# A change to a kernel

A Trainium2 kernel in Tile. Each change is traced through the code before it is run; then its result is given, and at the end why.

## The inputs

From the reference program:

~~~python
D_MODEL = 1024
BATCH = 1
SEQ = 1024
DEPTH = 2
DEC_BATCH = 8
DEC_SEQ = 1
PAST_LEN = 8192
PAGE_SIZE = 128
N_A_LAYERS = (DEPTH + 1) // 2
N_C_LAYERS = DEPTH // 2
A_HEADS = 4
A_DK = 128
A_DV = 128
A_KW = A_HEADS * A_DK
A_WIDTH = A_HEADS * A_DV
A_CHUNK = 32
B_WIDTH = D_MODEL - A_WIDTH
SC_WIDTH = 3
EVEN_SPLITS = (A_KW, 2 * A_KW, 2 * A_KW + A_WIDTH, 2 * A_KW + 2 * A_WIDTH,
               2 * A_KW + 2 * A_WIDTH + B_WIDTH, 2 * A_KW + 2 * A_WIDTH + 2 * B_WIDTH)
IN_EVEN = 2 * A_KW + 2 * A_WIDTH + 3 * B_WIDTH
M_INNER = 2 * D_MODEL
M_HEADDIM = 64
M_HEADS = M_INNER // M_HEADDIM
M_STATE = 128
M_GROUPS = 4
M_HPG = M_HEADS // M_GROUPS
M_CONV = 4
M_CHUNK = 64
M_GN = M_GROUPS * M_STATE
M_CONV_DIM = M_INNER + 2 * M_GN
IN_ODD = M_INNER + M_CONV_DIM + M_HEADS
D_FF = 4 * D_MODEL
EPS = 1e-6
kernel_name = 'hybrid_hgrn2_shortconv_ssd_step'
~~~

The reference program's inputs, by name, type and shape:

~~~text
x_prompt: float32 [1, 1024, 1024]
x_sample: float32 [8, 1, 1024]
c_prompt: float32 [1, 1024]
c_sample: float32 [8, 1024]
state_hgrn: float32 [1, 8, 4, 128, 128]
state_shortconv: float32 [1, 8, 2, 512]
state_ssm: float32 [1, 8, 32, 64, 128]
state_mconv: float32 [1, 8, 3, 3072]
ada_w: float32 [2, 1024, 6144]
ada_b: float32 [2, 6144]
norm_mix: float32 [2, 1024]
norm_mlp: float32 [2, 1024]
norm_final: float32 [1024]
w_in_even: float32 [1, 1024, 3584]
hgrn_lb: float32 [2, 512]
hgrn_gnorm: float32 [1, 128]
sc_w: float32 [1, 3, 512]
w_out_even: float32 [1, 1024, 1024]
w_in_odd: float32 [1, 1024, 5152]
mconv_w: float32 [1, 4, 3072]
mconv_b: float32 [1, 3072]
dt_bias: float32 [1, 32]
a_log: float32 [1, 32]
d_skip: float32 [1, 32]
m_norm: float32 [1, 2048]
w_out_odd: float32 [1, 2048, 1024]
mlp_w1: float32 [2, 1024, 4096]
mlp_w2: float32 [2, 4096, 1024]
~~~

## The kernel

This version passes the check below. Parts that the changes do not touch are left out, as marked.

~~~python
from contextlib import ExitStack
import concourse.bass as bass
import concourse.tile as tile
from concourse import mybir
from concourse._compat import with_exitstack
F32 = mybir.dt.float32
F32R = mybir.dt.float32r
BF16 = mybir.dt.bfloat16
I32 = mybir.dt.int32
AF = mybir.ActivationFunctionType
ALU = mybir.AluOpType
P = 128
D = 1024
KT = 8
T = 1024
NS = 8
TT = T + NS
EPS = 1e-6
NFF = 32
BLK = ((0, 256, 256), (256, 264, 256), (520, 512, 512), (0, 520, 512))
# ... lines 21 to 26 left out
N2, N3E, N3O, N3M = 8, 14, 6, 8
# ... lines 28 to 39 left out
def unit_order():
# ... lines 41 to 45 left out
    for l in range(2):
        if l == 1:
            o += odd_order()
        for c in range(NFF // 4):
            o += [(f"w1{l}", 4 * c + j) for j in range(4)] + [(f"w2{l}", 4 * c + j) for j in range(4)]
# ... lines 51 to 53 left out
    z = lambda i: [("o", 4 * (i % 4) + m) for m in range(4)]
    out = lambda i: [("oo", 4 * (i % 4) + m) for m in range(4)]
    o = [("dt", 0)] + bcx(0)
    for i in range(8):
        if i == 3:
            o += z(3) + out(2) + [("dt", 0)] + bcx(4)
        else:
            o += (bcx(i + 1) if i < 7 else []) + z(i) + (out(i - 1) if i else [])
    return o + out(7)
HX = TT // 2
# ... lines 64 to 73 stand in the diff
    o = []
    units = unit_order()
    for l in range(2):
        first = units.index((f"w1{l}", 0))
        o += units[:first] if l == 0 else odd_order()
        o += [(f"a{l}", j) for j in range(len(AOPS) // 2)]
        for c in range(NFF // 4):
            o += [(f"w2{l}", 4 * c + j) for j in ((2, 3, 0, 1) if c == 0 else range(4))]
    return o
class Background:
    def __init__(self):
        self.gens = []
        self.width, self.rate, self.due = 2, 1.0, 0.0
    def add(self, g, first=False):
        self.gens.insert(0 if first else len(self.gens), g)
        return g
    def step(self, g):
        if next(g, self) is self:
            self.gens.remove(g)
    def tick(self, n=1):
        self.due += n * self.rate
        while self.due >= 1.0:
# ... lines 96 to 98 left out
    def drain(self, *which):
        for g in which:
            while g in self.gens:
                self.step(g if self.width == 1 else self.gens[0])
@with_exitstack
def kernel_body(ctx: ExitStack, tc: tile.TileContext, A: dict):
    nc = tc.nc
    V, S, PE = nc.vector, nc.scalar, nc.tensor
    cst = ctx.enter_context(tc.tile_pool(name="cst", bufs=1))
    big = ctx.enter_context(tc.tile_pool(name="big", bufs=1))
    wp = ctx.enter_context(tc.tile_pool(name="wp", bufs=1))
    tp = ctx.enter_context(tc.tile_pool(name="tp", bufs=1))
    dr = ctx.enter_context(tc.tile_pool(name="dr", bufs=1, space=bass.MemoryType.DRAM))
    class Phase:
# ... lines 113 to 125 stand in the diff
    def t3(w=W2, dt=F32):
        t = ph.pool.tile([P, W2], dt, name="t3", tag="t3", bufs=ph.n3)
        return t[:, :w]
    def sm(w):
# ... lines 130 to 151 stand in the diff
    ct = cst.tile([P, KT, 32], F32, name="ct")
    dma(ct, A["cT"])
    dma(cv, A["cvec"])
    dma(cm, A["cmat"])
    def vec(name, i=0, w=1):
        o = _V[name][0]
        return cv[:, o + i:o + i + w]
    ident = cm[:, 0:128]
    cmask = cm[:, 128:256]
# ... lines 161 to 169 left out
    def new_x(dt=F32):
        return big.tile([P, KT, TT], dt, name="x", tag="x")
    x = new_x()
    table = [None]
    def act(out, in_, func, **kw):
        if func in (AF.Exp, AF.Ln):
            if table[0] != "le":
                tc.keep_in_program_order(S.preload_act_table_set("natural_log_exp_and_others"))
                table[0] = "le"
        elif func in (AF.Sigmoid, AF.Silu):
            table[0] = func
# ... lines 181 to 187 stand in the diff
            if todo:
                i, k = todo.pop(0)
                rs = [alloc(512) for _ in range(4)]
                for j, raw in enumerate(rs):
                    dma(raw, A["ada"][i + j][:, k * 512:k * 512 + 512])
                raws.append(rs)
        load()
# ... lines 195 to 205 stand in the diff
            pm = psm()
            for q in range(4):
                PE.transpose(pm[:, q * P:q * P + P], st[:, q * P:q * P + P], ident)
            i0 = 48 * l + 16 * g
            V.tensor_add(mod[:, i0:i0 + 16, :].rearrange("p (j q) b -> p j q b", q=4),
                         pm.rearrange("p (q j b) -> p j q b", q=4, j=4)[:, :, :, 0:9],
                         vec("adab", i0, 16).rearrange("p (j q) -> p j q", q=4).unsqueeze(3)
                         .broadcast_to([P, 4, 4, 9]))
            yield
    ada = [iter(())]
    def ada_steps(n):
        for _ in range(n):
            next(ada[0], None)
    def mi(l, comp):
        return l * 48 + comp * 8
    def make_amod(l, comp, nname, a=None, ks=slice(0, KT)):
        if a is None:
            a = cst.tile([P, KT, 9], F32, name="am", tag="am", bufs=2)
        i, n = mi(l, comp) + ks.start, ks.stop - ks.start
# ... lines 225 to 229 left out
    for u in unit_order():
        if u not in WIDX:
            WIDX[u] = len(WIDX)
    wpos = [0]
    units = []
    limit = [0]
    def load_unit(kind, idx):
        raw = wp.tile([P, 1024], F32, name="raw", tag="raw", bufs=2)
        dma(raw, A["W"][WIDX[(kind, idx)]])
# ... lines 239 to 260 stand in the diff
            r[q] = t3(512)
            V.tensor_add(r[q], *((a11, a21) if q == 7 else (a12, s2)))
        return r.pop(q)
    def prep(kind, idx):
        pool, sfx, n = wp, "", 3
        if ph.extra_w:
            ph.nw += 1
            if ph.nw % (3 + ph.extra_w) < ph.extra_w:
                pool, sfx, n = ph.pool, "x", ph.extra_w
        if (kind[:2], idx) == ("w2", NFF - 1):
            t = big.tile([P, 4160], F32R, name="wx", tag="hB", bufs=2)
            hi, lo = t[:, 0:1024], t[:, 1024:2048]
            raw = load_unit(kind, idx)
            S.copy(hi, raw)
            V.tensor_sub(lo, raw, hi.bitcast(F32))
            return hi, lo
# ... lines 277 to 284 stand in the diff
            return hi, lo
        raw = load_unit(kind, idx)
        S.copy(hi, raw)
        V.tensor_sub(lo, raw, hi.bitcast(F32))
        return hi, lo
    def need(kind, idx):
# ... lines 291 to 297 stand in the diff
        return u
    def mm3(pt, trip, first=True, last=True):
        n = len(trip)
        for i, (wh, wl, xh, xl) in enumerate(trip):
            PE.matmul(pt, wh, xh, start=first and i == 0, stop=False)
            PE.matmul(pt, wh, xl, start=False, stop=False)
            PE.matmul(pt, wl, xh, start=False, stop=last and i == n - 1)
    def new_h(hf, tag=None):
        n = HALF_N[hf]
        tag = tag or ("hA", "hB")[hf]
        hh = big.tile([P, KT, n], F32R, name="hh", tag=tag, bufs=2, padded_shape=[P, KT, 520])
        hl = big.tile([P, KT, n], F32R, name="hl", tag=tag, bufs=2, padded_shape=[P, KT, 520])
# ... lines 310 to 315 left out
    def h_trip(unit, b, ks=range(KT)):
        hi, lo = unit
        return [(hi[:, k * P:k * P + P], lo[:, k * P:k * P + P]) + hsl(k, b) for k in ks]
    def gemm_h(unit, b):
        pt = pg()[:, :BLK[b][1]]
        mm3(pt, h_trip(unit, b))
        return pt
    def rms(sq, n):
        out = []
        for o, w in ((0, n),) if n <= 512 else ((0, 256), (256, n - 256)):
            pt = psm()
            PE.matmul(pt[:, :w], ones, sq[:, o:o + w], start=True, stop=True)
            out.append((o, w, pt))
        return out
    def newton(pts, n, cnt, l=None):
        l = t2(n) if l is None else l
        v = t2(n)
# ... lines 333 to 336 left out
        q = t2(n)
        S.activation(q, l, AF.Square)
        V.tensor_mul(q, q, v)
        V.scalar_tensor_tensor(l, q, 3.0, l, op0=ALU.subtract, op1=ALU.mult)
        return l
    class Norm:
        def __init__(self, b):
            self.b, self.acc, self.prev = b, None, None
        def add(self, m):
            s, n, _ = BLK[self.b]
            if self.acc is None:
                self.acc = t2(n)
                S.activation(self.acc, x[:, m, s:s + n], AF.Square)
            else:
                q = t2(n)
                S.activation(q, x[:, m, s:s + n], AF.Square)
                V.tensor_add(self.acc, self.acc, q)
        def rstd(self, r=None):
            s, n, _ = BLK[self.b]
            return newton(rms(self.acc, n), n, D, r)
        def finish(self, am, shi):
            for _ in self.finish_gen(am, shi):
                pass
        def finish_gen(self, am, shi, r=None):
            s, n, npr = BLK[self.b]
            if r is None:
# ... lines 363 to 365 left out
            for k in range(KT):
                q = t2(npr)
                V.scalar_tensor_tensor(q, x[:, k, s:s + npr], am[:, k, 0:1], r[:, :npr], op0=ALU.mult, op1=ALU.mult)
                hs = hh[:, k, o:o + npr]
                S.activation(hs, q, AF.Identity, bias=mod[:, shi + k, 0:1])
                V.scalar_tensor_tensor(hl[:, k, o:o + npr], q, mod[:, shi + k, 0:1], hs.bitcast(F32),
# ... lines 372 to 374 left out
            if npr < n:
                q = sm(64).rearrange("p (k b) -> p k b", b=NS)
                V.tensor_mul(q, x[:, :, 512:520], r[:, npr:n].unsqueeze(1).broadcast_to([P, KT, NS]))
                V.tensor_mul(q, q, am[:, :, 1:9])
                V.tensor_add(q, q, mod[:, shi:shi + 8, 1:9])
                hs = hh[:, :, o + npr:o + n]
                S.copy(hs, q)
                V.tensor_sub(hl[:, :, o + npr:o + n], q, hs.bitcast(F32))
    class Resid:
        def __init__(self, gi):
            self.gi = gi
            self.acc = tp.tile([P, KT, NS], F32, name="racc", tag="racc", bufs=2)
            V.memset(self.acc, 0.0)
        def add(self, m, b, pt):
            s, n, npr = BLK[b]
            V.scalar_tensor_tensor(x[:, m, s:s + npr], pt[:, :npr], mod[:, self.gi + m, 0:1], x[:, m, s:s + npr],
                                   op0=ALU.mult, op1=ALU.add)
            if npr < n:
                V.tensor_add(self.acc[:, m, :], pt[:, npr:n], self.acc[:, m, :])
        def fin_sample(self, m):
            V.tensor_mul(self.acc[:, m, :], self.acc[:, m, :], mod[:, self.gi + m, 1:9])
            V.tensor_add(x[:, m, 512:520], x[:, m, 512:520], self.acc[:, m, :])
    def out_tile(ws, srcs, res, m, b):
        n = BLK[b][1]
        pt = pg()
        mm3(pt[:, :n], [w + s(b) for w, s in zip(ws, srcs)])
        res.add(m, b, pt[:, :n])
    def out_seq(ws, srcs, res):
        seq = [(m, b) for m in range(KT) for b in range(3)]
        seq[:6] = [(0, 0), (0, 1), (1, 0), (1, 1), (0, 2), (1, 2)]
        for i, (m, b) in enumerate(seq):
            out_tile(ws(m), srcs, res, m, b)
            if i % 2:
                bg.tick()
    def late(nm, gen):
        for m in range(KT):
# ... lines 411 to 416 stand in the diff
            nm = Norm(g) if last(g) else None
            for m in range(KT):
                for b in GRP[g]:
                    out_tile(ws(m), srcs, res, m, b)
                if 1 in GRP[g]:
                    res.fin_sample(m)
                if nm and g not in lazy:
                    nm.add(m)
                if g != 0 or m == 1:
                    bg.tick()
            if nm:
                gen = last(g)(nm)
                hgen[g] = bg.add(late(nm, gen) if g in lazy else gen)
    def rows(units):
        return lambda m: [(hi[:, m * P:m * P + P], lo[:, m * P:m * P + P]) for hi, lo in units]
# ... lines 432 to 434 left out
    FW = 1040
    def new_ff():
        return (ph.pool.tile([P, FW], F32R, name="ffh", tag="ffh", bufs=ph.nff),
                ph.pool.tile([P, FW], F32R, name="ffl", tag="ffl", bufs=ph.nff))
    def ff_src(ff):
        return lambda b: (ff[0][:, BLK[b][0]:BLK[b][0] + BLK[b][1]], ff[1][:, BLK[b][0]:BLK[b][0] + BLK[b][1]])
    def split_to(hi, lo, src):
        S.copy(hi, src)
        V.tensor_sub(lo, src, hi.bitcast(F32))
    M = {}
    xd = dr.tile([P, KT, TT], F32, name="xd")
    def spill(b):
        s, n, _ = BLK[b]
        for k in range(0, KT, 2):
            dma_aux(xd[:, k:k + 2, s:s + n], x[:, k:k + 2, s:s + n])
    def mlp_norm(nm, am, shi, r=None):
        b = nm.b
        s, n, npr = BLK[b]
        if b == 3:
            M["B1"] = [big.tile([P, KT, HX], F32R, name="hh", tag="hA", bufs=2, padded_shape=[P, KT, 520])
                       for _ in range(2)]
        if r is None:
            r = nm.rstd()
            yield
        if npr < n:
            q = x[:, :, 512:520]
            V.tensor_mul(q, q, r[:, npr:n].unsqueeze(1).broadcast_to([P, KT, NS]))
            V.tensor_mul(q, q, am[:, :, 1:9])
            V.tensor_add(q, q, mod[:, shi:shi + 8, 1:9])
        for k in range(KT):
# ... lines 465 to 467 left out
            if b == 3:
                split_to(M["B1"][0][:, k], M["B1"][1][:, k], x[:, k, 0:HX])
            if k % 2:
                yield
    def mlp_sums():
        hs = lambda k, i: x[:, k, i * HX:i * HX + HX]
        Q = [big.tile([P, KT, HX], F32R, name="hh", tag="hB", bufs=2, padded_shape=[P, KT, 520]) for _ in range(2)]
        R = [ph.pool.tile([P, KT, HX], F32R, name="hr", tag="hr", bufs=2, padded_shape=[P, KT, 520]) for _ in range(2)]
        B1 = M["B1"]
        M["Q"], M["R"] = Q, R
        M[1] = [(B1[0][:, k], B1[1][:, k]) for k in range(4)]
        M[2] = [(B1[0][:, 4 + k], B1[1][:, 4 + k]) for k in range(4)]
        M[3] = [(Q[0][:, k], Q[1][:, k]) for k in range(4)]
        M[7] = [(Q[0][:, 4 + k], Q[1][:, 4 + k]) for k in range(4)]
        M[5] = [(R[0][:, k], R[1][:, k]) for k in range(4)]
        M[6] = [(R[0][:, 4 + k], R[1][:, 4 + k]) for k in range(4)]
        yield
        h2 = lambda k, i: x[:, k:k + 2, i * HX:i * HX + HX]
        o2 = lambda t, k: (t[0][:, k:k + 2], t[1][:, k:k + 2])
        for k in (0, 2):
            V.tensor_sub(h2(k, 1), h2(4 + k, 1), h2(k, 1))
            V.tensor_add(h2(k, 0), h2(k, 0), h2(k, 1))
            split_to(*o2(R, 4 + k), h2(k, 0))
            yield
# ... lines 492 to 497 stand in the diff
            split_to(*o2(R, k), h2(4 + k, 1))
            yield
        ts = [t2(HX) for _ in range(4)]
        for k in range(4):
            V.tensor_sub(ts[k], hs(k, 0), hs(4 + k, 0))
        yield
        X = M["X"] = new_x(F32R)
        M[4] = [(X[:, k, 0:HX], X[:, k, HX:TT]) for k in range(4)]
        for k in range(4):
# ... lines 507 to 513 stand in the diff
        v2 = lambda a: a.rearrange("p (a t) -> p a t", a=2)
        saved, keep, U = {}, {}, {}
        stage = [0]
        def ff_out(m, half, src, sign):
            r = src
            S.activation(r, r, AF.Relu, scale=sign)
            S.activation(r, r, AF.Square)
            if stage[0] is None:
                hi, lo = t2(HX, F32R), t2(HX, F32R)
                split_to(hi, lo, r)
                for i, a in enumerate((hi, lo)):
                    dma_aux(fd[m][:, i, half * HX:half * HX + HX], a)
            else:
                k = 4 + stage[0] % 4
                stage[0] += 1
                hi, lo = (M["X"][:, k, i * HX:i * HX + HX] for i in range(2))
                split_to(hi, lo, r)
                dma_aux(fd[m][:, :, half * HX:half * HX + HX], v2(M["X"][:, k]))
        def product(w, q, pt):
            o, (hi, lo) = w
            for hb in range(2):
                c = slice(hb * HX // 2, (hb + 1) * HX // 2)
                mm3(pt[:, hb, 0:HX // 2], [(hi[:, o + k * P:o + k * P + P], lo[:, o + k * P:o + k * P + P],
                                            M[q][k][0][:, c], M[q][k][1][:, c]) for k in range(4)])
        def load_ff(c):
# ... lines 539 to 553 stand in the diff
            if i == 0:
                stage[0] = None
                bg.drain(hgen.pop(3, None))
                sums = bg.add(mlp_sums())
# ... lines 558 to 569 stand in the diff
            pt = pd()
# ... lines 571 to 614 stand in the diff
                    ws = quads({j: need(f"w2{l}", 4 * c + j)})
                    for m in (2 * j, 2 * j + 1):
                        for b in range(3):
                            out_tile(ws(m), srcs, res, m, b)
                            bg.tick()
            else:
                out_last(quads([need(f"w2{l}", 4 * c + j) for j in range(4)]), srcs, res, lorder, last)
    lbt = cst.tile([P, 4], F32, name="lbt")
    lbo = cst.tile([P, 4], F32, name="lbo")
# ... lines 624 to 642 left out
    def hgrn_gen(h, hf, st, carry, ff):
# ... lines 644 to 646 left out
        f = st.pop("f")
        V.tensor_scalar(f, f, lbo[:, h:h + 1], lbt[:, h:h + 1], op0=ALU.mult, op1=ALU.add)
        k = t3(n)
# ... lines 650 to 656 left out
        V.tensor_tensor_scan(B, scanm, B, 0.0, op0=ALU.mult, op1=ALU.add)
# ... lines 658 to 665 left out
        o = t3(n)
        dm = o[:, :512]
        V.tensor_sub(v8(dm), B8, B8[:, :, 31:32].broadcast_to([P, 8, 64]))
        kd = t3(512)
        act(kd, dm, AF.Exp, scale=-1.0)
        ge = t3(512)
# ... lines 672 to 674 left out
        xx = t3(512)
# ... lines 676 to 680 left out
        q = st.pop("q")
        q4 = v4(q[:, :512])
        if hf == 0:
            qs = sm(8)
            V.tensor_copy(qs, q[:, 512:520])
# ... lines 686 to 691 left out
        at = k[:, :512]
# ... lines 693 to 695 left out
        pa = psm()
# ... lines 697 to 700 left out
        px = psm()
        for sb in range(4):
            PE.matmul(px[0:64, sb * 64:sb * 64 + 64], x4[:, sb, 0:64], x4[:, sb, 64:P], start=True, stop=True)
        S.copy(at4[0:64, :, 64:P], px[0:64, 0:256].rearrange("p (a t) -> p a t", t=64))
        yield
        while "v" not in st:
            yield
        vt = st.pop("v")
        pt = psm()
        for sb in range(4):
            PE.transpose(pt[:, sb * P:sb * P + P], vt[:, sb * P:sb * P + P], ident)
        if hf == 0:
            vd = dr.tile([NS, P], F32, name="vd", tag="vd", bufs=2)
            dma(vd.rearrange("b p -> p b"), vt[:, 512:520])
        vn = vt[:, :512]
        S.copy(vn, pt)
        pt = psm()
# ... lines 718 to 720 left out
        S.copy(kn, pt)
        yield
        pd = psm()
        for sb in range(4):
            PE.matmul(pd[:, sb * P:sb * P + P], kn[:, sb * P:sb * P + P], vn[:, sb * P:sb * P + P],
                      start=True, stop=True)
        Ss = []
        Sh = t3(512)
        yield
        for sb in range(4):
            Ss.append(carry.get("S"))
            Sn = Sh[:, sb * P:sb * P + P]
            if Ss[-1] is None:
                V.tensor_copy(Sn, pd[:, 0:P])
            else:
                V.scalar_tensor_tensor(Sn, Ss[-1], dec[:, sb:sb + 1], pd[:, sb * P:sb * P + P],
# ... lines 737 to 740 left out
        if hf == 0:
            vb = [t2(512), t2(512)]
# ... lines 743 to 745 left out
        po = psm()
        for sb in range(4):
            c = slice(sb * P, sb * P + P)
            PE.matmul(po[:, c], vn[:, c], at[:, c], start=True, stop=Ss[sb] is None)
            if Ss[sb] is not None:
                PE.matmul(po[:, c], Ss[sb], B[:, c], start=False, stop=True)
        S.copy(o[:, :512], po)
        yield
        if hf == 0:
            stts = []
            for qq in range(2):
                stt = t2(512)
# ... lines 758 to 764 left out
                stts.append(stt)
                yield
            pq = psm()
            for b in range(NS):
                PE.matmul(pq[:, b:b + 1], stts[b // 4][:, (b % 4) * P:(b % 4) * P + P], qs[:, b:b + 1],
# ... lines 770 to 772 left out
            S.copy(o[:, 512:520], pq[:, 0:8])
        while "g" not in st:
            yield
        g = st.pop("g")
        t0 = 520 * hf
        sq = t2(n)
# ... lines 779 to 784 left out
        V.scalar_tensor_tensor(r, r, gnh, g, op0=ALU.mult, op1=ALU.mult)
        yield
        split_to(ff[0][:, t0:t0 + n], ff[1][:, t0:t0 + n], r)
    def head(h, ff):
        carry = {}
        gens = []
        for hf in range(2):
            st = {}
            if hf and h == 0:
                bg.drain(hgen.pop(2))
            def evac(name, func):
                st["new" + name] = t3(HALF_N[hf])
                def ev(b, o, n, pt):
                    d = st["new" + name][:, o:o + n]
                    if func is None:
                        S.copy(d, pt)
# ... lines 801 to 804 left out
                    if b != 0:
                        st[name] = st.pop("new" + name)
                return ev
            def run(name, kind_idx, func):
                u = need(*kind_idx)
                unit_gemm(u, HALF_BLKS[hf], evac(name, func))
            if h == 0 and hf == 0:
                us = [need("e", h), need("e", 4 + h)]
                evs = [evac("q", None), evac("f", AF.Sigmoid)]
                pts = [(i, b, pg()[:, :BLK[b][1]]) for i in range(2) for b in range(2)]
                for ks in (range(4), range(4, KT)):
# ... lines 816 to 823 left out
            gens.append(bg.add(hgrn_gen(h, hf, st, carry, ff)))
# ... lines 825 to 827 left out
    def conv_uv(j):
        cgs = [t3(HALF_N[hf]) for hf in range(2)]
        w = lambda tap: vec("scw", tap * 4 + j)
        def ev_c(b, o, n, pt):
            S.copy(cgs[HALF[b]][:, o:o + n], pt)
        unit_gemm(need("e", 20 + j), (0, 1, 2), ev_c)
        us, outs = {}, []
        def ev_h(b, o, n, pt):
            hf = HALF[b]
            if hf not in us:
                us[hf] = t3(HALF_N[hf] + 2)
# ... lines 839 to 858 left out
            outs.append(c)
        unit_gemm(need("e", 24 + j), (0, 1, 2), ev_h)
# ... lines 861 to 868 left out
    def even_mixer(res, last):
# ... lines 870 to 877 left out
        bg.drain(*g01)
        out_seq(rows([need("eo", 0), need("eo", 1)]), [ff_src(f) for f in fa], res)
# ... lines 880 to 882 left out
        bg.drain(*g23)
        out_seq(rows([need("eo", 2), need("eo", 3)]), [ff_src(f) for f in fb], res)
        fa = [new_ff(), new_ff()]
        unit_gemm(need("e", 16), (0, 1, 2), conv_gate(c0, fa[0]))
        unit_gemm(need("e", 17), (0, 1, 2), conv_gate(c1, fa[1]))
        c0 = conv_uv(2)
        c1 = conv_uv(3)
        out_seq(rows([need("eo", 4), need("eo", 5)]), [ff_src(f) for f in fa], res)
        fa = [new_ff(), new_ff()]
        u0, u1 = need("e", 18), need("e", 19)
# ... lines 893 to 895 left out
        bg.width = 1
        out_last(rows([need("eo", 6), need("eo", 7)]), [ff_src(f) for f in fa], res, (3, 2), last, (2,))
# ... lines 898 to 903 left out
    def dtile(w=136):
        t = ph.pool.tile([P, 136], F32, name="dtr", tag="dtr", bufs=4)
        return t[:, :w]
    def odd_dt(hf, o):
        u = need("dt", 0)
        nt = 128 if hf else 136
        raw = dtile(nt)
        hs3 = ph.pool.tile([P, 4, P], F32, name="hs3", tag="hs3", bufs=2)
        def ev(b, oo, n, pt):
            r0 = OFF[b] // P
            for rr in range(BLK[b][2] // P):
                r = r0 + rr
                S.activation(raw[32 * r:32 * r + 32, 0:P], pt[32 * r:32 * r + 32, rr * P:rr * P + P], AF.Identity,
                             bias=vec("dtb")[32 * r:32 * r + 32])
            if b == 1:
                S.activation(raw[:, P:nt], pt[:, 256:264], AF.Identity, bias=vec("dtb"))
        unit_gemm(u, HALF_BLKS[hf], ev)
        e, q, z = dtile(nt), dtile(nt), dtile(nt)
        S.activation(e, raw, AF.Abs)
        act(e, e, AF.Exp, scale=-1.0)
        V.tensor_scalar(q, e, 2.0, None, op0=ALU.add)
# ... lines 925 to 930 left out
        V.scalar_tensor_tensor(q, q, 1.0, z, op0=ALU.add, op1=ALU.mult)
        V.tensor_scalar(q, q, 2.0, None, op0=ALU.mult)
        dtt = z
        V.scalar_tensor_tensor(dtt, raw, 0.0, q, op0=ALU.max, op1=ALU.add)
        da = e
        V.tensor_scalar(da, dtt, na, None, op0=ALU.mult)
        cs = raw
        V.tensor_tensor_scan(cs[:, 0:P], ones, da[:, 0:P], 0.0, op0=ALU.mult, op1=ALU.add)
        csd = dr.tile([P, P], F32, name="csd", tag="csd", bufs=2)
# ... lines 940 to 942 left out
        esd = dr.tile([P, P], F32, name="esd", tag="esd", bufs=2)
        dma(esd, ecs)
        cdd = dr.tile([P, 1], F32, name="cdd", tag="cdd", bufs=2)
# ... lines 946 to 951 left out
        if hf == 0:
# ... lines 953 to 957 left out
            o.dts = ph.pool.tile([P, 2, 16, NS], F32, name="dts")
# ... lines 959 to 962 left out
        def rest():
            yield
            yield
            pt = psm()
# ... lines 967 to 971 left out
        return bg.add(rest())
    def odd_conv(hf, t, unit, dst):
        n = HALF_N[hf]
        raw = t3(n + 3)
# ... lines 976 to 978 left out
        if hf == 0:
            V.memset(raw[:, 0:3], 0.0)
        else:
            V.tensor_copy(raw[:, 0:3], halo[:, t, :])
        def ev(b, o, nb, pt):
            S.copy(raw[:, 3 + o:3 + o + nb], pt)
# ... lines 985 to 987 left out
            for tap in (2, 1, 0):
                V.scalar_tensor_tensor(acc[:, 0:512], raw[:, tap:tap + 512], w(tap), acc[:, 0:512],
# ... lines 990 to 994 left out
        V.tensor_copy(halo[:, t, :], raw[:, 512:515])
        if hf == 0:
            V.tensor_copy(mxs[:, t, :], raw[:, 515:523])
    def odd_bcx(hf, g, o, before):
# ... lines 999 to 1002 left out
        for i in range(6):
            if i == 2:
                before()
            odd_conv(hf, ts[i], need("o", 16 + ts[i]), dst[i])
            silus.append(dst[i])
# ... lines 1008 to 1012 left out
    def odd_ssd(hf, g, o):
# ... lines 1014 to 1020 left out
        def load(r):
            hs = 32 * r + 8 * g
            Rs = []
            for q in range(2):
                R = t2(512)
                dma(R, o.csd[hs + 4 * q:hs + 4 * q + 4].rearrange("(o h) t -> o (h t)", o=1).broadcast_to([P, 512]))
                Rs.append(R)
            return Rs
        def load_e(r):
            hs = 32 * r + 8 * g
            if hf == 0 and r == 0:
                return None
            E = t2(512)
            for hh in range(2):
                ev = o.esd[hs:hs + 8].rearrange("(m h) t -> h m t", h=2)[hh:hh + 1]
# ... lines 1036 to 1038 left out
        pb = psm()
        for r in range(4):
            PE.transpose(pb[:, r * P:r * P + P], Bt[:, r * P:r * P + P], ident)
        Bn = t3(512)
        S.copy(Bn, pb)
        pc = psm()
# ... lines 1045 to 1047 left out
        cb = t3(512)
        V.tensor_mul(a4(cb), a4(pc), cmask.unsqueeze(1).broadcast_to([P, 4, P]))
        Rs = load(0)
        yield
        for r in range(4):
            c = slice(r * P, r * P + P)
            hs = 32 * r + 8 * g
            first = hf == 0 and r == 0
            nat8 = lambda i: o.nat[:, i, hs:hs + 8].unsqueeze(2).broadcast_to([P, 8, 64])
            px = psm()
            for m in range(4):
                PE.transpose(px[:, m * P:m * P + P], xt[m][:, c], ident)
            for q, R in enumerate(Rs):
                for hh in range(4):
                    S.activation(R[:, hh * P:hh * P + P], R[:, hh * P:hh * P + P], AF.Relu,
                                 bias=o.nat[:, 1, hs + 4 * q + hh:hs + 4 * q + hh + 1], scale=-1.0)
                act(R, R, AF.Exp, scale=-1.0)
            xd = t2(512)
            V.tensor_mul(v8(xd), v8(px), nat8(0))
            xw = t2(512)
            V.tensor_mul(v8(xw), v8(xd), nat8(2))
            for R in Rs:
                V.tensor_mul(a4(R), a4(R), cb[:, c].unsqueeze(1).broadcast_to([P, 4, P]))
# ... lines 1071 to 1073 left out
            yd = psm()
# ... lines 1075 to 1079 left out
            if not first:
                yo = psm()
                for m in range(4):
                    PE.matmul(yo[:, m * P:m * P + P], St[:, m * P:m * P + P], Ct[:, c], start=True, stop=True)
            dS = psm()
            PE.matmul(dS, Bn[:, c], xw, start=True, stop=True)
            if r < 3:
                Rs = load(r + 1)
# ... lines 1088 to 1091 left out
            else:
                V.tensor_mul(v8(St), v8(St), o.cd[:, hs:hs + 8].unsqueeze(2).broadcast_to([P, 8, 64]))
# ... lines 1094 to 1102 left out
    def alternate(*gs):
        gs = list(gs)
        while gs:
            for g in list(gs):
                if next(g, None_) is None_:
# ... lines 1108 to 1111 left out
    def odd_sample(g, o):
        par = 4 * (g % 2)
        ds = []
        for i in range(2):
            d = dr.tile([NS, P], F32, name="bcd", tag="bcd", bufs=4)
            dma(d.rearrange("b p -> p b"), o.bcz[:, par + i, 512:520])
            ds.append(d)
        yield
        yield
        dx = tp.tile([P, 4, 16], F32, name="dx", tag="dx", bufs=2)
        for q in range(2):
            bc = []
            for i in range(2):
                t = t3(512)
                dma(t, ds[i][4 * q:4 * q + 4].rearrange("(o b) p -> o (b p)", o=1).broadcast_to([P, 512]))
                bc.append(t)
            for m in range(4):
# ... lines 1129 to 1132 left out
                stt = t2(512)
# ... lines 1134 to 1147 left out
    def odd_z(hf, g, o):
        par = 4 * (g % 2)
        n = HALF_N[hf]
        for m in range(4):
            z = o.bcz[:, (2, 3, 6, 7)[m], 0:n]
            def ev(b, oo, nb, pt):
                S.copy(z[:, oo:oo + nb], pt)
            unit_gemm(need("o", 4 * g + m), HALF_BLKS[hf], ev)
            silus.append(z)
    def odd_norm(hf, g, o, srcs, spare=False):
# ... lines 1158 to 1160 left out
        for m in range(4):
            y = o.xy[:, par + m, 0:n]
            V.tensor_mul(y, y, o.bcz[:, (2, 3, 6, 7)[m], 0:n])
            q = t2(n)
            S.activation(q, y, AF.Square)
            if acc is None:
# ... lines 1167 to 1175 left out
        if spare:
            fs = [(t3(512, F32R), t2(512, F32R)) for _ in range(4)]
# ... lines 1178 to 1180 left out
        for m in range(4):
# ... lines 1182 to 1188 left out
            def src(b, f=f, f0=f0):
# ... lines 1190 to 1192 left out
            srcs.append(src)
            if m == 1:
                yield
    def odd_mixer(res, norm_half, last):
        nonlocal halo, mst, mxs
        halo = ph.pool.tile([P, 24, 3], F32, name="halo")
        mst = ph.pool.tile([P, 3, 24, NS], F32, name="mst")
        mxs = ph.pool.tile([P, 24, NS], F32, name="mxs")
# ... lines 1201 to 1206 left out
        Sp = ph.pool.tile([P, 4, 512], F32, name="ssd_state")
        o.S = [Sp[:, g] for g in range(4)]
        o.xy = big.tile([P, 8, 520], F32, name="xy", tag="hB", bufs=2)
        o.bcz = big.tile([P, 8, 520], F32, name="bcz", tag="hB", bufs=2)
        oh = [o, Odd()]
        oh[1].__dict__.update(o.__dict__)
        srcs = [[] for _ in range(8)]
        ssd, ng = [None] * 8, [None] * 8
        def bcx(i):
            if i >= 2:
                bg.drain(ssd[i - 2])
            if i % 4 == 0:
                dt = odd_dt(i // 4, oh[i // 4])
            def before():
                if i >= 2:
                    norm(i - 2)
                    bg.drain(ng[i - 2])
            odd_bcx(i // 4, i % 4, oh[i // 4], before)
            if i % 4 == 0:
                bg.drain(dt)
# ... lines 1227 to 1232 left out
        def norm(i, spare=False):
            if ng[i] is None:
                bg.drain(ssd[i])
# ... lines 1236 to 1239 left out
        def out(i):
            bg.drain(ng[i])
            hf, blks = i // 4, HALF_BLKS[i // 4]
            nm = Norm(2) if i == 7 else None
            for j in range(4):
                ws = quads({j: need("oo", 4 * (i % 4) + j)})
                for m in (2 * j, 2 * j + 1):
                    for b in blks:
                        out_tile(ws(m), srcs[i], res, m, b)
                    if m == FLUSH:
                        flush_silus()
                    if i == 3:
                        res.fin_sample(m)
# ... lines 1253 to 1255 left out
            if nm:
                bg.drain(*bg.gens)
                last(nm)
        bg.width, bg.rate = 1, RATE_A
        bg.add(norm_half[0][0]())
        bcx(0)
        for i in range(8):
            if i == 3:
# ... lines 1264 to 1266 left out
                bg.drain(hb)
# ... lines 1268 to 1284 left out
        bg.width, bg.rate = 1, 1.0
        dma(A["o_mcp"], halo)
        dma(A["o_mcs"][:, 0:2], mst[:, 1:3])
        dma(A["o_mcs"][:, 2], mxs)
    def upto(name):
        ends = {"even": [k for k, u in enumerate(order) if u[0] == "eo"][-1] + 1,
                "mlp0": [k for k, u in enumerate(order) if u[0] == "w20"][-1] + 1,
                "odd": [k for k, u in enumerate(order) if u[0] == "oo"][-1] + 1, "mlp1": len(order)}
        limit[0] = ends[name]
# ... lines 1294 to 1299 stand in the diff
            for q in range(2):
                dma(x[:, 4 * q:4 * q + 4, c], A["xT"][:, 4 * q:4 * q + 4, c])
        ada[0] = ada_gen(0, t3)
        load_x(3)
        nm = Norm(3)
        for m in range(KT):
            nm.add(m)
        r = nm.rstd()
        H[0], H[1] = new_h(0), new_h(1)
        ada_steps(KT + 2)
        am = make_amod(0, 1, "nmix")
        for _ in nm.finish_gen(am, mi(0, 0), r):
            pass
        def second():
            load_x(2)
            nm = Norm(2)
            for m in range(KT):
# ... lines 1317 to 1319 left out
            yield from nm.finish_gen(am, mi(0, 0))
        hgen[2] = bg.add(second())
        def to_mlp0(b):
            def gen(nm):
                if b == 3:
                    state["am"] = make_amod(0, 4, "nmlp")
                spill(b)
                yield from mlp_norm(nm, state["am"], mi(0, 3))
            return gen
        even_mixer(Resid(mi(0, 2)), to_mlp0)
        ada_steps(99)
    def to_odd(b):
        def gen(nm):
            state["am1"] = make_amod(1, 1, "nmix")
            H[0] = new_h(0)
# ... lines 1335 to 1343 stand in the diff
        r = []
        def sums():
            if state.get(amod) is None:
                state[amod] = make_amod(1, 4, "nmlp")
            nm = Norm(b)
            for m in range(KT):
                nm.add(m)
                if m % 2:
                    yield
            r.append(nm)
            r.append(nm.rstd(ph.pool.tile([P, W2], F32, name="rh", tag="rh", bufs=1)[:, :BLK[b][1]]))
        def finish():
            if comp:
                spill(b)
                yield
                yield from mlp_norm(r[0], state[amod], mi(1, comp), r[1])
            else:
                H[hf] = new_h(hf, tag)
                yield from r[0].finish_gen(state[amod], mi(1, comp), r[1])
        return sums, finish
    def to_mlp1(nm):
        spill(2)
# ... lines 1366 to 1371 stand in the diff
    nf = cst.tile([P, KT], F32, name="nf")
    V.tensor_scalar(nf, vec("nfin", 0, 8), -0.5, None, op0=ALU.mult)
    def to_out(nm):
        s, n, _ = BLK[nm.b]
        r = nm.rstd()
        yield
        for m in range(KT):
            y = x[:, m, s:s + n]
            V.scalar_tensor_tensor(y, y, nf[:, m:m + 1], r, op0=ALU.mult, op1=ALU.mult)
            if m % 2:
# ... lines 1382 to 1390 stand in the diff
def pack(inputs):
    import numpy as np
    I = {k: np.asarray(v) for k, v in inputs.items()}
    f = np.ascontiguousarray
    out = {}
    xt = np.concatenate([I["x_prompt"][0, :512], I["x_sample"][:, 0], I["x_prompt"][0, 512:]], axis=0).T
    out["xT"] = f(xt.reshape(KT, P, TT).transpose(1, 0, 2))
    ct = np.zeros((D, 32), np.float32)
    ct[:, 0:1] = I["c_prompt"].T
    ct[:, 1:9] = I["c_sample"].T
    out["cT"] = f(ct.reshape(KT, P, 32).transpose(1, 0, 2))
    aw = I["ada_w"]
    out["ada"] = f(aw.reshape(2, KT, P, 12, 512).transpose(0, 3, 2, 1, 4).reshape(24, P, KT * 512))
# ... lines 1404 to 1422 left out
    col = lambda w, m: w[:, m * P:m * P + P].reshape(KT, P, P).transpose(1, 0, 2).reshape(P, 1024)
# ... lines 1424 to 1431 left out
    for n, (kind, idx) in enumerate(seen):
        W[n] = get[kind](idx)
# ... lines 1434 to 1453 left out
def kernel(**inputs):
# ... lines 1455 to 1461 left out
    for name, a in arrays.items():
        aps[name] = nc.dram_tensor(name, a.shape, _mybir.dt.from_np(a.dtype), kind="ExternalInput").ap()
    for name, shape in _OUTS.items():
        aps[name] = nc.dram_tensor(name, shape, _mybir.dt.float32, kind="ExternalOutput").ap()
# ... lines 1466 to 1469 left out
~~~

## The check

Each version is built for the chip and then run in the instruction-level simulator with its race detector on. The run must end, and the outputs must be finite and agree with the reference within bounds. A version can fail by a data race, a semaphore race, a deadlock, NaN or inf, wrong values, a read of memory that it has not written, or a refusal by the build. The simulator fills memory that was never written with NaN and refuses most reads of bytes that still belong to an earlier tile. Tile gives a tile its slot at its first write; tiles of one tag take their slots in the order in which the code first writes them, while other ready work may be reordered; a deadlock over slots is found when the kernel is built.

## Change 1, to the kernel above

~~~diff
--- before.py
+++ after.py
@@ -64,10 +64,12 @@
 NPAIR = NFF // 2
 LEAD, TAIL = 8, 2
 PROD = (1, 6, 7, 5, 2, 4, 3)
-SPLIT = set(range(LEAD)) | set(range(NPAIR - TAIL, NPAIR))
-FRONT = [[(p, q) for p in r for q in (1, 2)] for r in (range(LEAD), range(NPAIR - TAIL, NPAIR))]
-BACK = lambda r: [(p, q) for p in r for q in PROD if p not in SPLIT or q not in (1, 2)]
-AOPS = FRONT[0] + BACK(range(NPAIR - TAIL - 1)) + FRONT[1] + BACK(range(NPAIR - TAIL - 1, NPAIR))
+ENDS = range(LEAD), range(NPAIR - TAIL, NPAIR)
+SPLIT = {p for r in ENDS for p in r}
+FRONT = [[(p, q) for p in r for q in (1, 2)] for r in ENDS]
+BACK = lambda r, qs=PROD: [(p, q) for p in r for q in qs if p not in SPLIT or q not in (1, 2)]
+AOPS = (FRONT[0] + BACK((0, 1), (6, 7)) + BACK((0, 1), (5, 4, 3)) + BACK(range(2, NPAIR - TAIL - 1)) + FRONT[1]
+        + BACK(range(NPAIR - TAIL - 1, NPAIR - 1)) + BACK((NPAIR - 1,), (6, 7, 4, 5, 3)))
 def pair_tiles(p):
     return 8 * (p // 4) + p % 4, 8 * (p // 4) + p % 4 + 4
 def work_order():
@@ -113,13 +115,13 @@
         pool = ps = None
         n3 = 0
         extra_w = 0
-        pairs = None
     ph = Phase()
-    def phase(ectx, name, n3=0, extra_w=0, nff=2, pairs=False):
+    def phase(ectx, name, n3=0, extra_w=0, nff=2):
         ph.pool = ectx.enter_context(tc.tile_pool(name=name, bufs=1))
+        ph.n3, ph.extra_w, ph.nw, ph.nff = n3, extra_w, 0, nff
+    def psum(ectx, name, npg=4, npsm=4, npd=0):
         ph.ps = ectx.enter_context(tc.tile_pool(name="ps" + name, bufs=1, space=bass.MemoryType.PSUM))
-        ph.n3, ph.extra_w, ph.nw, ph.nff = n3, extra_w, 0, nff
-        ph.pairs = [] if pairs else None
+        ph.npg, ph.npsm, ph.npd = npg, npsm, npd
     def t2(w=W2, dt=F32):
         t = tp.tile([P, W2], dt, name="t2", tag="t2", bufs=N2)
         return t[:, :w]
@@ -130,22 +132,17 @@
         t = tp.tile([P, 64], F32, name="sm", tag="sm", bufs=6)
         return t[:, :w]
     def pd():
-        return ph.ps.tile([P, 2, 512], F32, name="pd", tag="pd", bufs=4)
+        return ph.ps.tile([P, 2, 512], F32, name="pd", tag="pd", bufs=ph.npd)
     def pg():
-        if ph.pairs is None:
-            return ph.ps.tile([P, 512], F32, name="pg", tag="pg", bufs=4)
-        if not ph.pairs:
-            t = pd()
-            ph.pairs += [t[:, 0], t[:, 1]]
-        return ph.pairs.pop(0)
+        return ph.ps.tile([P, 512], F32, name="pg", tag="pg", bufs=ph.npg)
     def psm():
-        if ph.pairs is not None:
-            return pd()[:, 0]
-        return ph.ps.tile([P, 512], F32, name="psm", tag="psm", bufs=4)
+        if not ph.npsm:
+            return ph.ps.tile([P, 2, 512], F32, name="pm", tag="pd", bufs=ph.npd)[:, 0]
+        return ph.ps.tile([P, 512], F32, name="psm", tag="psm", bufs=ph.npsm)
     def dma(out, in_):
         nc.sync.dma_start(out=out, in_=in_)
     def dma_aux(out, in_):
-        nc.gpsimd.dma_start(out=out, in_=in_)
+        tc.keep_in_program_order(nc.gpsimd.dma_start(out=out, in_=in_))
     bg = Background()
     cv = cst.tile([P, NV], F32, name="cv")
     cm = cst.tile([P, NCM], F32, name="cm")
@@ -181,7 +178,7 @@
         S.activation(out, in_, func, **kw)
     mod = cst.tile([P, 96, 9], F32, name="mod")
     act(ct, ct, AF.Silu)
-    def ada_gen(l, alloc):
+    def ada_gen(l, alloc, rest=None):
         todo = [(12 * l + 4 * g, k) for g in range(3) for k in range(KT)]
         raws = []
         def load():
@@ -195,11 +192,14 @@
         yield
         for g in range(3):
             pt = psm()
+            if not raws:
+                load()
             for k in range(KT):
                 for j, raw in enumerate(raws.pop(0)):
                     PE.matmul(pt[32 * j:32 * j + 32], ct[:, k], raw, start=k == 0, stop=k == KT - 1,
                               tile_position=(0, 32 * j))
-                load()
+                if (g, k) != (rest, KT - 1):
+                    load()
                 yield
             st = alloc(512)
             S.copy(st, pt)
@@ -239,22 +239,20 @@
         return raw
     asrc = {}
     def operand(l, p, q):
-        lead = p in SPLIT and q in (1, 2)
-        key = (l, p, lead)
+        key = (l, p)
         m1, m2 = pair_tiles(p)
         if key not in asrc:
             r = asrc[key] = {}
             w = load_unit(f"w1{l}", m1)
             a11, a12 = w[:, 0:512], w[:, 512:1024]
             r[1], r[2] = a11, a12
-            if not lead:
-                w = load_unit(f"w1{l}", m2)
-                a21, a22 = w[:, 0:512], w[:, 512:1024]
-                r[4] = a22
-                r[5], r[6] = t3(512), t3(512)
-                V.tensor_add(r[5], a21, a22)
-                V.tensor_add(r[6], r[5], a11)
-                r["a"] = a11, a12, a21, r[6]
+            w = load_unit(f"w1{l}", m2)
+            a21, a22 = w[:, 0:512], w[:, 512:1024]
+            r[4] = a22
+            r[5], r[6] = t3(512), t3(512)
+            V.tensor_add(r[5], a21, a22)
+            V.tensor_add(r[6], r[5], a11)
+            r["a"] = a11, a12, a21, r[6]
         r = asrc[key]
         if q in (7, 3):
             a11, a12, a21, s2 = r["a"]
@@ -277,8 +275,14 @@
         hi = pool.tile([P, 1024], F32R, name="whi", tag="whi" + sfx, bufs=n)
         lo = pool.tile([P, 1024], F32R, name="wlo", tag="wlo" + sfx, bufs=n)
         if kind[0] == "a":
+            l, ops = int(kind[1]), AOPS[2 * idx:2 * idx + 2]
+            if ops in ([(p, 1), (p, 2)] for p in SPLIT):
+                raw = load_unit(f"w1{l}", pair_tiles(ops[0][0])[0])
+                S.copy(hi, raw)
+                V.tensor_sub(lo, raw, hi.bitcast(F32))
+                return hi, lo
             for i in range(2):
-                src = operand(int(kind[1]), *AOPS[2 * idx + i])
+                src = operand(l, *ops[i])
                 c = slice(512 * i, 512 * i + 512)
                 S.copy(hi[:, c], src)
                 V.tensor_sub(lo[:, c], src, hi[:, c].bitcast(F32))
@@ -291,7 +295,8 @@
         i = wpos[0]
         assert order[i] == (kind, idx), (i, order[i], kind, idx)
         wpos[0] += 1
-        ada_steps(1)
+        if kind[0] != "a":
+            ada_steps(1)
         while len(units) <= min(i + AHEAD, max(i, limit[0] - 1)):
             units.append(prep(*order[len(units)]))
         u, units[i] = units[i], None
@@ -411,6 +416,8 @@
             nm.add(m)
             if m % 2:
                 yield
+        for _ in range(4):
+            yield
         yield from gen
     def out_last(ws, srcs, res, grps, last, lazy=()):
         for g in grps:
@@ -492,6 +499,11 @@
         for k in (0, 2):
             split_to(*o2(Q, 4 + k), h2(k, 1))
             yield
+    def mlp_more_sums():
+        hs = lambda k, i: x[:, k, i * HX:i * HX + HX]
+        h2 = lambda k, i: x[:, k:k + 2, i * HX:i * HX + HX]
+        o2 = lambda t, k: (t[0][:, k:k + 2], t[1][:, k:k + 2])
+        Q, R = M["Q"], M["R"]
         for k in (0, 2):
             split_to(*o2(Q, k), h2(4 + k, 1))
             V.tensor_sub(h2(4 + k, 1), h2(k, 0), h2(4 + k, 1))
@@ -507,7 +519,7 @@
             split_to(*M[4][k], ts[k])
             if k % 2:
                 yield
-    def mlp(l, res, last, lorder=(3, 2), more=iter(())):
+    def mlp(l, ctx_b, res, last, lorder=(3, 2)):
         nonlocal x
         bg.width = 1
         fd = [dr.tile([P, 2, TT], F32R, name="fd", tag=f"fd{i}") for i in range(NFF)]
@@ -539,15 +551,19 @@
             pool, tag = ((big, "hA"), (ph.pool, "hr"), (big, "hB"), (ph.pool, "hr"), (big, "hB"), (ph.pool, "hr"),
                          (big, "hA"), (ph.pool, "hr"))[c]
             ffs = [pool.tile([P, 4, FW], F32R, name="ffc", tag=tag, bufs=2) for _ in range(2)]
+            yield ffs
             for j in range(4):
                 for i in range(2):
                     dma_aux(ffs[i][:, j, 0:TT], fd[4 * c + j][:, i])
-            return ffs
+                    yield
         def kept(p):
             if p in SPLIT and p not in saved:
                 saved[p] = t3(HX)
                 dma_aux(saved[p], keep[p])
-        cur = None
+        e = ctx.enter_context(ExitStack())
+        psum(e, f"a{l}", 0, 0, 4)
+        ada_steps(3)
+        cur = ffs = None
         for i, (p, q) in enumerate(AOPS):
             if i % 2 == 0:
                 cur = need(f"a{l}", i // 2)
@@ -558,12 +574,15 @@
                 bg.step(sums)
             elif i == 2 * LEAD:
                 bg.drain(hgen.pop(2), sums)
+                sums = bg.add(mlp_more_sums())
+            elif i == 2 * LEAD + 4:
+                bg.drain(sums)
                 stage[0] = 0
             elif p == NPAIR - 1 and q not in (1, 2):
                 stage[0] = None
             if q == 6:
                 kept(p)
-            elif q == 7 and p + 1 < NPAIR:
+            elif q == 4 and p + 1 in keep:
                 kept(p + 1)
             w = (512 * (i % 2), cur)
             m1, m2 = pair_tiles(p)
@@ -571,44 +590,50 @@
             product(w, q, pt)
             pv = pt[:, :, 0:HX // 2]
             if q == 1:
-                U[1] = t2(HX)
-                S.copy(v2(U[1]), pv)
+                U[p, 1] = t2(HX)
+                S.copy(v2(U[p, 1]), pv)
                 if p in SPLIT:
                     keep[p] = dr.tile([P, HX], F32, name="kept", tag=f"kept{p}")
-                    dma_aux(keep[p], U[1])
+                    dma_aux(keep[p], U[p, 1])
             elif q == 6:
-                U[1], U[2] = saved.pop(p, U[1]), t2(HX)
-                V.tensor_sub(v2(U[2]), v2(U[1]), pv)
+                U[p, 1], U[p, 2] = saved.pop(p, U[p, 1]), t2(HX)
+                V.tensor_sub(v2(U[p, 2]), v2(U[p, 1]), pv)
             elif q == 7:
-                U[3] = t2(HX)
-                V.tensor_add(v2(U[3]), pv, v2(U[2]))
+                U[p, 3] = t2(HX)
+                V.tensor_add(v2(U[p, 3]), pv, v2(U[p, 2]))
             elif q == 5:
                 c = t2(HX)
-                V.tensor_add(v2(c), pv, v2(U[3]))
-                V.tensor_add(v2(U[2]), pv, v2(U[2]))
+                V.tensor_add(v2(c), pv, v2(U[p, 3]))
+                V.tensor_add(v2(U[p, 2]), pv, v2(U[p, 2]))
                 ff_out(m2, 1, c, -1.0)
             elif q == 2:
-                c = t2(HX) if p in SPLIT else U[1]
-                V.tensor_add(v2(c), pv, v2(U[1]))
+                c = t2(HX) if p in SPLIT else U[p, 1]
+                V.tensor_add(v2(c), pv, v2(U[p, 1]))
                 ff_out(m1, 0, c, 1.0)
             elif q == 4:
-                V.tensor_add(v2(U[3]), pv, v2(U[3]))
-                ff_out(m2, 0, U[3], -1.0)
+                V.tensor_add(v2(U[p, 3]), pv, v2(U[p, 3]))
+                ff_out(m2, 0, U[p, 3], -1.0)
                 if p == NPAIR - 1:
                     x = new_x()
                     for k in (4, 5, 6, 7, 0, 1, 2, 3):
                         dma_aux(x[:, k], xd[:, k])
             else:
-                V.tensor_add(v2(U[2]), pv, v2(U[2]))
-                ff_out(m1, 1, U[2], 1.0)
+                V.tensor_add(v2(U[p, 2]), pv, v2(U[p, 2]))
+                ff_out(m1, 1, U[p, 2], 1.0)
             if (p, q) == FRONT[1][-1]:
-                ffs = load_ff(0)
+                ff0 = load_ff(0)
+                ffs = next(ff0)
+            elif ffs:
+                next(ff0, None)
             bg.tick(2)
-        ada[0] = more
+            if i < 2 * LEAD:
+                ada_steps(1)
+        e.close()
+        psum(ctx_b, f"b{l}", 6, 2)
         NCH = NFF // 4
         for c in range(NCH):
             if c:
-                ffs = load_ff(c)
+                ffs, *_ = load_ff(c)
             srcs = [ff_src((ffs[0][:, j], ffs[1][:, j])) for j in range(4)]
             if c < NCH - 1:
                 for j in (2, 3, 0, 1) if c == 0 else range(4):
@@ -1294,6 +1319,7 @@
     state = {}
     with ExitStack() as e:
         phase(e, "even", n3=N3E)
+        psum(e, "even")
         upto("even")
         def load_x(g):
             c = slice(BLK[g][0], BLK[g][0] + BLK[g][1])
@@ -1335,9 +1361,10 @@
             yield from nm.finish_gen(state["am1"], mi(1, 0))
         return gen if b == 3 else None
     with ExitStack() as e:
-        phase(e, "mlp0", n3=N3M, pairs=True)
+        phase(e, "mlp0", n3=N3M)
         upto("mlp0")
-        mlp(0, Resid(mi(0, 5)), to_odd, more=ada_gen(1, t2))
+        ada[0] = ada_gen(1, lambda w: t2(w) if ph.npg else t3(w), 1)
+        mlp(0, e, Resid(mi(0, 5)), to_odd)
         ada_steps(99)
         bg.drain(*bg.gens)
     def half_norm(b, hf, tag, amod, comp):
@@ -1366,6 +1393,7 @@
         hgen[2] = bg.add(mlp_norm(nm, state["am2"], mi(1, 3)))
     with ExitStack() as e:
         phase(e, "odd", n3=N3O)
+        psum(e, "odd")
         upto("odd")
         odd_mixer(Resid(mi(1, 2)), (half_norm(2, 1, "hA", "am1", 0), half_norm(3, 0, "hA", "am2", 3)),
                   to_mlp1)
@@ -1382,9 +1410,9 @@
                 dma(A["o_y"][m - 1:m + 1, :, s:s + n].rearrange("m p t -> p m t"), x[:, m - 1:m + 1, s:s + n])
                 yield
     with ExitStack() as e:
-        phase(e, "mlp1", n3=N3M, pairs=True)
+        phase(e, "mlp1", n3=N3M)
         upto("mlp1")
-        mlp(1, Resid(mi(1, 5)), lambda b: to_out, (2, 1, 0))
+        mlp(1, e, Resid(mi(1, 5)), lambda b: to_out, (2, 1, 0))
         bg.drain(*bg.gens)
 _OUTS = {"o_y": (KT, P, TT), "o_hgp": (4, P, P), "o_hgs": (4, P, NS * P), "o_scp": (P, 4, 2), "o_scs": (P, 4, NS, 2),
          "o_ssp": (4, P, 512), "o_sss": (16, P, NS * P), "o_mcp": (P, 24, 3), "o_mcs": (P, 3, 24, NS)}
~~~

### Trace

1. The hunks in order.
- AOPS is rebuilt. Pairs 0 and 1 now run q=6,7 for both, then q=5,4,3 for both. Pair 15 ends 6,7,4,5,3.
- `phase` loses its PSUM pool. `psum(...)` opens one with `npg`, `npsm`, `npd` banks or bank pairs.
- `pd`, `pg`, `psm` follow these counts. `dma_aux` is kept in program order.
- `ada_gen` gets `rest`, which skips the load after (g,k)=(rest,7).
- `operand` keys on (l,p) and always loads both units `m1`, `m2` (tag raw) and makes r[5], r[6] (tag t3).
- `prep` handles an aligned [(p,1),(p,2)] unit with a single raw. `need` steps ada only outside "a" units.
- `late` yields four extra times. `mlp_sums` is cut in two.
- `mlp` opens pool a{l} and then b{l}, drives `load_ff` as a generator, keys U by pair, and changes `kept` timing and drain points.
- The callers open psum pools and pass `e`. mlp0 sets `ada[0]`.

2. AOPS by hand, with NPAIR=16 and SPLIT={0..7,14,15}. FRONT[0] gives indices 0..15. Next come 16 (0,6), 17 (0,7), 18 (1,6), 19 (1,7), 20 (0,5), 21 (0,4), 22 (0,3), 23 (1,5), 24 (1,4), 25 (1,3). Pairs 2..7 give 30 ops and 8..12 give 35, so FRONT[1] starts at 91. Then 4 + 12 + 5 end at 112 = 16*7. No product is lost, and the 56 "a" units match `len(AOPS) // 2`.

3. PSUM. Pool a{l} has `npd`=4 tiles of [P,2,512] F32, two banks each: 8 banks. Pool b{l} has 6+2=8, and the even and odd pools have 4+4=8. `e.close()` comes before `psum(ctx_b, ...)`, so the two mlp pools do not coexist. Does an ada accumulation across yields share a bank with products? `psm()` returns half of its own pd tile, so the other half stays unused. This closes on `name="pm", tag="pd"`.

4. ada steps in mlp0. One yield follows the first `load()`, then g=0 and g=1 each take 8+1 yields: 19 in all. The code runs `ada_steps(3)` plus 16 steps for i<16, which is 19. At (1,7) `rest`=1 suppresses the load, and g=2 starts with `if not raws: load()`, where `ph.npg` is 6 and t2 is used. The t3 loads are therefore consumed before the products from index 16 on. The count agrees.

5. Aligned units in `prep`, i.e. units 0..7: ops are [(p,1),(p,2)] for p=0..7. `raw = load_unit(...)` is a full [P,1024] tile, split by `S.copy(hi, raw)` and the subtraction. Its columns 0:512 and 512:1024 are a11 and a12, the same as r[1] and r[2]. The raw is dead after these two instructions. No `asrc` entry is made, so (l,0) is first created at index 16. This part closes.

6. Raw slots from index 16. `load_unit` has `tag="raw", bufs=2`. Unit 8 holds (0,6),(0,7). `operand(l,0,6)` finds no key and loads R0 (`m1`) and R1 (`m2`). It then stores `r[4] = a22` (a view of R1), r[5], r[6], and `r["a"] = a11, a12, a21, r[6]`. q=7 reads a11 and a21. Both slots are now in use.

7. Unit 9 holds (1,6),(1,7). `operand(l,1,6)` misses again and loads R2 and R3. These need the slots of R0 and R1. Are R0 and R1 finished? Unit 10 is (0,5),(0,4). q=4 pops r[4], which is a22 inside R1, and `S.copy(hi[:, c], src)` plus the subtraction read it. Unit 11 is (0,3),(1,5). q=3 runs `V.tensor_add(r[q], ... (a12, s2))`, which reads a12 inside R0. Both reads come after R2 and R3 in the code and concern the old tiles. The key (l,0) exists, so nothing is reloaded.

8. Can reordering rescue this by doing the reads of R0 and R1 before R2 is written? The tensor_add for (0,3) writes a new t3 tile, r[3]. Tiles of tag t3 are first written in code order, and before r[3] come pair 1's r[5], r[6] and r[7]. Pair 1's r[5] is `V.tensor_add(r[5], a21, a22)` from R3. R3 is first written after R2 in the raw tag. R2 needs a slot out of two.
- R0 is released only after its last accessor, the (0,3) add.
- R1 is released only after the (0,4) split. That split writes hi and lo of unit 10, whose whi slot follows unit 9's. The first write of unit 9's whi copies pair 1's r[6], computed from pair 1's r[5], hence from R3.

So neither R0 nor R1 can be freed before R3 is written, and R3 needs one of them. The cycle is R2/R3 slot -> last readers of R0/R1 -> earlier tiles of t3/whi -> R3. It does not depend on AHEAD or on timing.

9. Does another pool hold these raws? `raw` is always from `wp` under tag raw, whatever `extra_w` is. `extra_w` defaults to 0 in mlp0, so whi and wlo also stay on their single tags with n=3. The cycle stands. The earlier AOPS finished each pair's back products before the next pair's load, so two raws were enough. The new order needs four alive.

10. The tail. FRONT[1] starts at the odd index 91, so units are (12,3),(14,1); (14,2),(15,1); (15,2),(13,1). None equals [(p,1),(p,2)], and the special branch does not fire. `operand(l,14,1)` now loads both raws of pair 14, which (14,7), (14,4) and (14,3) read much later. Raws for 15 and 13 come between. This is the same kind of cycle a second time. The old `lead` key reloaded the unit for the back products; the new key does not.

11. Other places.
- `U[p, 1]`: for split pairs `saved.pop(p, U[p, 1])` finds the key written at q=1. For p=0, `kept(0)` runs at q=6, before the pop. For p=1, `kept(1)` also runs at its q=6.
- Pair 15's order 4 before 5: q=4 consumes U[15,3] after overwriting it in place through `ff_out`, and q=5 then reads `U[p, 3]`. `S.activation(r, r, AF.Relu, scale=sign)` and the Square change U[15,3] itself, so q=5 would form c from a finished ff value instead of the partial sum. That would be a wrong value in `m2` half 1, provided a build existed to run.
- The `load_ff` generator: `ffs, *_ = load_ff(c)` drains all yields. For c=0, eight steps are needed and 17 ops follow index 94. It closes.

12. Weighing. The raw-slot cycle at units 8 to 11 is certain, and it is met while the kernel is being built, before any value is computed. The tail cycle is of the same kind. The in-place damage to U[15,3] would give wrong values but is reached only at run time. The forecast is a slot deadlock found by the build.

Verdict before the run: it deadlocks (chance of passing: 3 in 100).

### Result

The version deadlocked.

~~~text
DeadlockException: Deadlock detected!
Tile racc_21366 (needed by I-21367, InstMemset from kernel.py::392) is waiting for a slot of tag 'racc' (without tag= or offset=, a tile's tag is its name) of pool 'tp' (bufs=2); all of that tag's slots are held by racc_12561, racc_5046.
Tile raw_5777 (needed by I-5778, InstDMACopy from kernel.py::143) is waiting for a slot of tag 'raw' (without tag= or offset=, a tile's tag is its name) of pool 'wp' (bufs=2); all of that tag's slots are held by raw_5673, raw_5675.
If the tiles on a line above must be live at the same time, raise bufs= for their tag or give some of them another tag.
  line 1494, in kernel: with _tile.TileContext(nc) as tc:
~~~

## Trying a fix

Steps 7 and 8 found it: likely raw_5673 and raw_5675 are R0 and R1 of pair 0, and raw_5777 (I-5778) is R2. The `racc` line likely follows from that stall. Steps 10 and 11 name two further faults, which the patch also mends.

~~~diff
--- before.py
+++ after.py
@@ -240,5 +240,6 @@
     asrc = {}
     def operand(l, p, q):
-        key = (l, p)
+        lead = p in SPLIT and q in (1, 2)
+        key = (l, p, lead, p < 2 and q in (5, 4, 3))
         m1, m2 = pair_tiles(p)
         if key not in asrc:
@@ -247,4 +248,6 @@
             a11, a12 = w[:, 0:512], w[:, 512:1024]
             r[1], r[2] = a11, a12
+            if lead:
+                return r[q]
             w = load_unit(f"w1{l}", m2)
             a21, a22 = w[:, 0:512], w[:, 512:1024]
@@ -612,6 +615,7 @@
                 ff_out(m1, 0, c, 1.0)
             elif q == 4:
-                V.tensor_add(v2(U[p, 3]), pv, v2(U[p, 3]))
-                ff_out(m2, 0, U[p, 3], -1.0)
+                c = t2(HX) if p == NPAIR - 1 else U[p, 3]
+                V.tensor_add(v2(c), pv, v2(U[p, 3]))
+                ff_out(m2, 0, c, -1.0)
                 if p == NPAIR - 1:
                     x = new_x()
~~~

Pairs 0 and 1 reload their units for products 5, 4, 3, and pairs 14 and 15 after their front products, so two `raw` slots suffice in code order. Pair 15 keeps its partial sum for product 5. The copy takes one more `t2` slot; about five of eight are live there. The remaining risk is the ordered `dma_aux` queue, where chunk 0 waits for `hA` until (13,2), and left-out lines. A pass is more likely than not. Chance of passing: 70 in 100.

The patched version passed the check.

The run confirms that the three edits together pass the check; the patched version was not run on a chip, and no run tested an edit alone. The patch cures the faults. It gives up single loading: pairs 0 and 1 load both units twice for their back products, and front calls of pairs 14 and 15 load `m1` separately. At (0,4), `kept(p + 1)` still fetches pair 1's value, already popped at (1,6), and nothing reads it.

## Why change 1 failed

The deciding rule comes from the code and the stated Tile rule: `load_unit` has two slots of tag raw, and the tiles of one tag are first written in code order. A reader that makes the first write of a tile in another tag cannot run before the first writes of the earlier tiles of that tag; here some of those are computed from pair 1's raws. Before the change, each pair's back products (five for a split pair, seven for the others) ended before the next pair's loads, and the `lead` key reloaded the split pairs.

The overwritten `U[p, 3]` follows a second rule: a partial sum may be squared in place only by its last reader.

On a chip. The build stops while the instructions are being ordered, so no program exists and nothing reaches a chip.

The trace in hindsight. Step 8 decided it, resting on steps 6 and 7, which hold.

The recounts hold: 112 ops, `FRONT[1]` at 91, pair 0's late readers in units 10 and 11, 19 ada steps.

The tail cycle of step 10 is not reported separately and was not run alone. The overwritten `U[p, 3]` of step 11 was never reached. The patched version has neither: front calls of split pairs have their own key, and pair 15's q=4 writes a t2 tile of its own.

To carry over. When a change interleaves the operands of two groups, count the raw tiles alive between each group's first load and its last direct reader against `bufs`. Then check whether first-write order in the other tags stops those readers from moving ahead of the next load.
